# A change to a kernel

A Trainium2 kernel in raw Bass. Each change is traced through the code before it is run; then its result is given, and at the end why.

## The inputs

From the reference program:

~~~python
D_MODEL = 1024
BATCH = 1
SEQ = 1024
DEPTH = 1
PLE_DIM = 256
EPS = 1e-6
GLA_HEADS = 4
GLA_DK = 64
GLA_DV = 128
GLA_RANK = 16
GLA_TAU = 16.0
GLA_CHUNK = 64
GLA_WIDTH = GLA_HEADS * GLA_DV
NSA_HEADS = 8
NSA_KV_HEADS = 2
NSA_GROUP = NSA_HEADS // NSA_KV_HEADS
NSA_DH = 64
NSA_WIDTH = NSA_HEADS * NSA_DH
NSA_KVW = NSA_KV_HEADS * NSA_DH
CMP_LEN = 32
CMP_STRIDE = 16
CMP_HIDDEN = 2 * NSA_DH
SLC_BLOCK = 64
SLC_TOPN = 16
WINDOW = 512
Q_BLOCK = 128
N_BRANCH = 3
ROPE_THETA = 500000.0
ROPE_DIM = NSA_DH // 4
MIX_WIDTH = GLA_WIDTH + NSA_WIDTH
SPLIT_SIZES = [
    GLA_HEADS * GLA_DK,
    GLA_HEADS * GLA_DK,
    GLA_WIDTH,
    GLA_RANK,
    GLA_WIDTH,
    NSA_WIDTH,
    NSA_KVW, NSA_KVW,
    NSA_KVW, NSA_KVW,
    NSA_KVW, NSA_KVW,
    NSA_HEADS * N_BRANCH,
    NSA_WIDTH,
]
IN_WIDTH = int(sum(SPLIT_SIZES))
SPLIT_POINTS = [int(v) for v in np.cumsum(SPLIT_SIZES)[:-1]]
kernel_name = "hymba_gla_nsa_sandwich_ple"
_drawn_inputs = setup_inputs
def setup_inputs(seed: int = 0) -> dict:
    key = jax.random.key(seed)
    ks = jax.random.split(key, 24)
    f32 = jnp.float32
    def nrm(k, shape, scale):
        return jax.random.normal(k, shape, f32) * scale
    def gain(k, shape):
        return 1.0 + 0.01 * jax.random.normal(k, shape, f32)
    L = DEPTH
    return {
        "x": nrm(ks[0], (BATCH, SEQ, D_MODEL), 1.0),
        "p": nrm(ks[1], (DEPTH, BATCH, SEQ, PLE_DIM), 1.0),
        "pre_norm": gain(ks[2], (L, D_MODEL)),
        "w_in": nrm(ks[3], (L, D_MODEL, IN_WIDTH), D_MODEL ** -0.5),
        "gla_a_up": nrm(ks[4], (L, GLA_RANK, GLA_HEADS * GLA_DK), GLA_RANK ** -0.5),
        "gla_a_bias": nrm(ks[5], (L, GLA_HEADS * GLA_DK), 0.1),
        "gla_out_norm": gain(ks[6], (L, GLA_DV)),
        "cmp_pos_k": nrm(ks[7], (L, CMP_LEN, NSA_DH), 0.02),
        "cmp_w1_k": nrm(ks[8], (L, CMP_LEN * NSA_DH, CMP_HIDDEN), (CMP_LEN * NSA_DH) ** -0.5),
        "cmp_w2_k": nrm(ks[9], (L, CMP_HIDDEN, NSA_DH), CMP_HIDDEN ** -0.5),
        "cmp_pos_v": nrm(ks[10], (L, CMP_LEN, NSA_DH), 0.02),
        "cmp_w1_v": nrm(ks[11], (L, CMP_LEN * NSA_DH, CMP_HIDDEN), (CMP_LEN * NSA_DH) ** -0.5),
        "cmp_w2_v": nrm(ks[12], (L, CMP_HIDDEN, NSA_DH), CMP_HIDDEN ** -0.5),
        "w_out": nrm(ks[13], (L, MIX_WIDTH, D_MODEL), MIX_WIDTH ** -0.5),
        "post_norm": gain(ks[14], (L, D_MODEL)),
        "ple_proj": nrm(ks[15], (L, PLE_DIM, D_MODEL), PLE_DIM ** -0.5),
        "ple_gate": nrm(ks[16], (L, D_MODEL, D_MODEL), D_MODEL ** -0.5),
        "ple_norm": gain(ks[17], (L, D_MODEL)),
    }
def setup_inputs(seed=0):
    import zlib
    import numpy as np
    out = dict(_drawn_inputs(seed))
    spreads = {}
    factors = {'pre_norm': 4.432,
     'gla_out_norm': 46.924,
     'cmp_pos_k': 90.107,
     'cmp_pos_v': 157.159,
     'post_norm': 124.55,
     'ple_norm': 200.0,
     'gla_a_bias': 2.776}
    for name, (base, spread) in spreads.items():
        noise = np.random.default_rng([zlib.crc32(name.encode()), seed]).standard_normal(out[name].shape)
        drawn = base * np.exp(spread * noise) if base else spread * noise
        out[name] = __import__('jax').numpy.asarray(drawn.astype(out[name].dtype))
    for name, factor in factors.items():
        out[name] = (out[name] * factor).astype(out[name].dtype)
    return out
~~~

## The kernel

This version passes the check below. Parts that the changes do not touch are left out, as marked.

~~~python
from contextlib import ExitStack
import numpy as np
import concourse.bass as bass
from concourse import mybir
F32 = mybir.dt.float32
F32R = mybir.dt.float32r
BF16 = mybir.dt.bfloat16
U16 = mybir.dt.uint16
U32 = mybir.dt.uint32
ALU = mybir.AluOpType
ACT = mybir.ActivationFunctionType
FREE = mybir.AxisListType.X
P = 128
# ... lines 14 to 20 left out
CLEN, CSTR = 32, 16
# ... lines 22 to 39 left out
def shape_constants():
# ... lines 41 to 47 left out
    end = np.arange(P, dtype=np.float32) * CSTR + CLEN - 1
    angc = (end[:, None] * inv.astype(np.float32)).astype(np.float32)
# ... lines 50 to 66 left out
    for n, z in enumerate(LEVELS):
# ... lines 68 to 76 left out
def build_program(nc, a):
    chunks = chunk_plan()
    cidx = {c[0]: i for i, c in enumerate(chunks)}
# ... lines 80 to 167 left out
    XB = [sb(f"gla_x{i}", [P, 2, SEQ], F32, at) for i, at in enumerate((R7, R7 + 8192, R6))]
# ... lines 169 to 209 left out
    PSUM = ctx.enter_context(nc.psum_tensor("psum", [P, 8, 512], F32))
# ... lines 211 to 291 left out
    s_qtr = sem("qk_turned")
    s_qhi = sem("qk_hi")
    s_qlo = sem("qk_lo")
    s_qk = sem("scores")
# ... lines 296 to 345 left out
    def reader(c, b):
        name = chunks[c][0]
        if name in plain:
            return "A" if b % 2 == 0 else "D"
        return "A" if name in ("pgA", "pgB") else "D"
    order = [(c, b) for c in range(len(chunks)) for b in range(chunks[c][3])]
    read_count = {}
    n_read = {"A": 0, "D": 0}
# ... lines 354 to 357 left out
    def wait_read(eng, c, b):
        eng.wait_ge(s_eva if reader(c, b) == "A" else s_evd, read_count[c, b])
    def wait_chunk_read(eng, c):
        last = {reader(c, b): b for b in range(chunks[c][3])}
        for b in last.values():
            wait_read(eng, c, b)
# ... lines 364 to 370 left out
    for c, k in piece:
        used_count.append((used_count[-1] if used_count else 0) + (c > 0 and k < final_piece(c)))
    def wait_used(eng, i):
        c, k = piece[i]
        if k < final_piece(c):
            eng.wait_ge(s_wused, used_count[i])
        elif k == chunks[c][2] - 1:
            eng.wait_ge(s_bank, bank0[c + 1])
        else:
            eng.wait_ge(s_bank, bank0[c] + 4)
    def normed(t):
        return TMP[:, t]
    def w_hi(i):
        if i < KD:
            return AGH[:, i]
        late = i - (len(piece) - 2)
        return Wh[:, i % SPLIT] if late < 0 else WX[:, late, 0]
    def w_lo(i):
        if i < KD:
            return AGL[:, i]
        late = i - (len(piece) - 2)
        return Wl[:, i % SPLIT] if late < 0 else WX[:, late, 1]
    def w_in(i):
        return AGR[:, i] if i < KD else raw[:, i % RAW]
    def wait_loaded(eng, i):
        if i < KD:
            eng.wait_ge(s_ag[[lo <= i < hi for lo, hi in LOADS].index(True)], 48)
        else:
            eng.wait_ge(s_raw[i % RAW], 16 * ((i - KD) // RAW + 1))
    def turned_parts(u):
        lo, hi = GROUPS[min(u // 4, 2)]
        ks = [2 * (u % 4), 2 * (u % 4) + 1] if u < KD else [u - KD]
        return [(k, lo, hi, bank(3 + u % 5)[:, n * 256:n * 256 + (hi - lo) * P]) for n, k in enumerate(ks)]
    def halves(ap, z, first):
        v = ap.rearrange("p c (n z) -> p (c n) z", z=z)
        return v[:, :, 0:z // 2] if first else v[:, :, z // 2:z]
    def level_bank(lev, half, par):
        return 4 * (lev % 3 == 1 or lev == 6) + 2 * half + par
    qorder = ((3, 2, 1, 0, 4, 5, 6, 7), (7, 0, 6, 1, 5, 2, 4, 3))
    EARLY = 4
    TRING, ORING = 2, 2
    steps = [(kv, qt, br) for kv in range(NKV) for qt in qorder[kv] for br in range(3)]
    def head_column(g):
        return (g % 2 * 2 + g // 2) * P
    def span(qt, br):
        if br == 0:
            return 0, NCMP
        n = qt + 1 if br == 1 else min(qt + 1, WT)
        return (qt + 1 - n) * P, n * P
    units = []
    first_unit = []
    for s, (kv, qt, br) in enumerate(steps):
        first_unit.append(len(units))
        units += [(s, i) for i in range(-(-span(qt, br)[1] // P))]
    first_unit.append(len(units))
    scaler = ("P", "APAP", "VPAP")
    events, event_of = [], {}
    for s_, (kv_, qt_, br_) in enumerate(steps):
        for g_ in range(GRP if br_ else 1):
            event_of[s_, g_] = len(events)
            events.append((s_, g_))
    def masked_count(s, g):
        return sum(1 for t, h in events[:event_of[s, g] + 1] if steps[t][2])
    def turned_width(s):
        return GRP * P if steps[s][2] else 2 * P
    def compressed_count(s):
        return s // 3 + 1
    def bank_pair(s, g):
        return event_of[s, g] % 2 * 2
    def pair_freed(s, g):
        return events[event_of[s, g] - 2] if event_of[s, g] >= 2 else None
    def scores_at(s, g):
        nk = span(*steps[s][1:])[1]
        first = 128 if nk == 640 else 0
        b = bank_pair(s, g)
        return PSUM[:, b:b + 2].rearrange("p a b -> p (a b)")[:, first:first + nk], 512 - first
    def scaled_count(e, s):
        return sum(scaler[br].count(e) for _, _, br in steps[:s + 1])
    stacks = [("q", h, 0) for h in range(4)] + [("c", 0, 0)] + [("k", h, 0) for h in (0, 2, 1, 3)] \
        + [("q", 0, 1), ("k", 0, 1), ("q", 1, 1), ("k", 2, 1), ("q", 2, 1), ("k", 1, 1), ("q", 3, 1), ("k", 3, 1)]
    first_half, soon = 9, 13
    stack_bank = [4, 5, 0, 2, 4, 5, 4, 5, 4] + [5, 4, 5, 4] + [1, 3, 1, 3]
# ... lines 453 to 458 stand in the diff
        late = EARLY <= s // 3 < EARLY + 2 and s % 3 == 1
        return first_unit[s - 5 + late]
    def stacks_needed(step):
        kv, qt, br = step
        if qt >= NT // 2:
            return len(stacks) if kv else soon
        last = [("q", 2 * kv + 1, 0), ("c", 0, 0) if br == 0 else ("k", (br - 1) * NKV + kv, 0)]
        return max(stacks.index(x) for x in last) + 1
    def attention_timeline():
        ops, after = {}, {}
        for k in range(KD):
            if k >= 2:
                ops["gate_hi", k] = "A", 630, 5
                after["gate_hi", k] = [("gate_mm", k - 3)]
                ops["gate_lo", k] = "G", 1310, 0
                after["gate_lo", k] = [("gate_hi", k)]
            if k < WHOLE:
                ops["gate_mm", k] = "P", 2880, 5
                after["gate_mm", k] = [("gate_lo", k)]
        for b in range(4):
            ops["gate_end", b] = "P", 680 * (KD - WHOLE) + 160, 5
            after["gate_end", b] = [("gate_lo", KD - 1)]
            ops["gate_z", b] = "V", 690, 0
            after["gate_z", b] = [("gate_end", b)]
            ops["first_mul", b] = "V", 680, 100
            after["first_mul", b] = []
            ops["gate_mul", b] = "V", 680, 0
            after["gate_mul", b] = [("gate_sig", 0), ("gate_z", 3)]
        ops["gate_sig", 0] = "A", 5320, 0
        after["gate_sig", 0] = [("gate_z", 2), ("first_mul", 3)]
        for u, (kind, _, half) in enumerate(stacks):
            before = [v for v in range(u) if stack_bank[v] == stack_bank[u]]
            late = 16 if u >= soon else 0
            ops["stack_turn", u] = "P", {"q": 600, "k": 1100, "c": 450}[kind], late
            after["stack_turn", u] = [("stack_lo", v) for v in before[-1:]]
            if u in stack_piece:
                after["stack_turn", u] += [("gate_mm", stack_piece[u])]
            elif half:
                after["stack_turn", u] += [("gate_end", 3), ("gate_z", gate_bank["nzB"].index(stack_bank[u]))]
            ops["stack_hi", u] = "A", {"q": 1200, "k": 600, "c": 280}[kind], late
            after["stack_hi", u] = [("stack_turn", u)]
            ops["stack_lo", u] = "V", {"q": 1390, "k": 690, "c": 290}[kind], late
            after["stack_lo", u] = [("stack_hi", u)]
        for s, step in enumerate(steps):
            nk = span(*step[1:])[1]
            freed = pair_freed(s, 0)
            after_pair = lambda f: [] if f is None else [("mask_max", GRP * f[0] + f[1]) if steps[f[0]][2] else ("csum", f[0])]
            reuse = ("turn", buffer_free(s) - 1)
            if step[2] == 0:
                ops["cscore", s] = "P", 600, s
                after["cscore", s] = after_pair(freed) + [("stack_lo", stacks_needed(step) - 1)]
                for kind, eng, dur, *deps in (("csum", "V", 680, ("cscore", s), reuse), ("cmask", "G", 670, ("csum", s)),
                                              ("cmax", "V", 400, ("cmask", s)), ("csub", "G", 610, ("cmax", s)),
                                              ("cexp", "A", 410, ("csub", s)), ("gate", "V", 620, ("cexp", s)),
                                              ("gates", "G", 200, ("gate", s)), ("cscale", "G", 610, ("gates", s))):
                    ops[kind, s] = eng, dur, s
                    after[kind, s] = deps + [("gate_mul", 3)] * (s == 3 * EARLY)
                continue
            for g in range(GRP):
                n = GRP * s + g
                ops["score", n] = "P", 0.86 * nk + 290, s
                after["score", n] = after_pair(pair_freed(s, g)) + [("stack_lo", stacks_needed(step) - 1)]
                ops["mask_max", n] = "V", 1.04 * nk + 158, s
                after["mask_max", n] = [("score", n), reuse]
                ops["exponent", n] = "A", 0.845 * nk + 375, s
                after["exponent", n] = [("mask_max", n)]
                e = scaler[step[2]][g]
                ops["scale" + e, n] = e if e != "P" else "G", {"V": 0.7, "A": 0.84, "P": 2.5}[e] * nk + {"V": 210, "A": 285, "P": 285}[e], s
                after["scale" + e, n] = [("gates", s)]
            ops["gate", s] = "V", 173, s
            after["gate", s] = [("exponent", GRP * s + GRP - 1)]
            ops["gates", s] = "G", 200, s
            after["gates", s] = [("gate", s)]
        for u, (s, i) in enumerate(units):
            j = s // 3
            few = steps[s][2] == 0
            ops["turn", u] = "P", 380 if few else 600, s
            after["turn", u] = ([("scale" + scaler[steps[s][2]][g], GRP * s + g) for g in range(GRP)]
                                if steps[s][2] else [("cscale", s)]) + [("low", u - TRING), ("stack_lo", soon - 1)]
            ops["high", u] = "A", 384 if few else 597, s
            after["high", u] = [("turn", u), ("values", u - 4)] + [("gate_lo", KD - 1) if u < 3 else ("gate_end", 3)] * (u < 4)
            ops["low", u] = "V", 418 if few else 686, s
            after["low", u] = [("high", u)] + [("gate_end", 3)] * (u < 4)
            ops["values", u] = "P", 690, s
            after["values", u] = [("low", u), ("output", j - ORING), ("gate_z", j if j < ORING else 3)]
        for j in range(2 * NT):
            ops["half", j] = "A", 600, 3 * j + 2
            after["half", j] = [("values", first_unit[3 * j + 3] - 1), ("output", j - 1)]
            ops["output", j] = "V", 1300, 3 * j + 2
            after["output", j] = [("half", j), ("gate_mul", 3)]
        kinds = ["values", "half", "output", "low", "high", "turn", "gate", "gates", "cmax", "cexp", "csub", "cmask", "cscale", "scaleV", "scaleA", "scaleP",
                 "exponent", "csum", "mask_max", "cscore", "score", "gate_z", "gate_mul", "first_mul", "gate_sig", "stack_lo", "stack_hi", "stack_turn",
# ... lines 551 to 561 stand in the diff
                e = ops[op][0]
                rest[op] = ops[op][1] + max([remaining(u) + hand.get(e + ops[u][0], 0) for u in users[op]], default=0)
# ... lines 564 to 590 stand in the diff
    def probs(s):
        kv, qt, br = steps[s]
        if br == 2 and s // 3 < EARLY:
            return PSL[:, (s // 3) % 2, :, 512:1024]
        return (PCM, PSL, PWN)[br][:, (s // 3) % 2]
    block = ctx.enter_context(nc.Block())
    @block.sync
    def _(sp):
        sp.dma_start(CT[:], a["consts"]).then_inc(s_const, 16)
        sp.dma_start(gpre[:], a["pre_norm"][0].rearrange("(k p) -> p k", p=P),
                     allow_slow_non_contiguous=True).then_inc(s_const, 16)
        def load_x(t):
            sp.dma_start(XN[:, t], a["x"][0, t * P:(t + 1) * P, :]).then_inc(s_x[t], 16)
        def load_rank_pieces(n):
            lo, hi = LOADS[n]
            rows, w = slice(lo * P, hi * P), a["w_in"][0]
            for at, col, size in ((0, NG_, 32), (32, GA, RANK), (48, NKC, 256)):
                sp.dma_start(AGR[:, lo:hi, at:at + size],
                             w[rows, col:col + size].rearrange("(k p) c -> p k c", p=P)).then_inc(s_ag[n], 16)
        def load_piece(i):
            c, k = piece[i]
            name = chunks[c][0]
            if i >= KD + RAW:
                sp.wait_ge(s_wlo, i - RAW + 1)
            dst, s_in = raw[:, i % RAW], s_raw[i % RAW]
            if name in wide:
                k, half = divmod(k, 2)
            rows = slice(k * P, (k + 1) * P)
            w = a["w_in"][0]
            if name[:2] in ("wo", "pg", "pp"):
                w = {"wo": a["w_out"], "pg": a["ple_gate"], "pp": a["ple_proj"]}[name[:2]][0]
                col = 512 * half
            else:
                col = {"gqk": GQ, "gv": GV_, "kv3": NKS, "nq": NQ_, "gz": GZ_, "nzA": NZ_, "nzB": NZ_}[name]
            sp.dma_start(dst, w[rows, col:col + 512]).then_inc(s_in, 16)
        load_x(0)
        load_x(1)
        for n in range(len(LOADS)):
            load_rank_pieces(n)
        for t in range(2, NT):
            load_x(t)
        sp.dma_start(GAU[32:32 + RANK, :], a["gla_a_up"][0]).then_inc(s_gau, 16)
        sp.dma_start(GBI[:], a["gla_a_bias"][0].rearrange("(c p) -> p c", p=P),
                     allow_slow_non_contiguous=True).then_inc(s_gau, 16)
        for i in range(KD, KD + RAW):
            load_piece(i)
        sp.wait_ge(s_wlo, KD)
        for n, (w1, w2, pe) in enumerate((("cmp_w1_k", "cmp_w2_k", "cmp_pos_k"),
                                          ("cmp_w1_v", "cmp_w2_v", "cmp_pos_v"))):
            for l in range(16):
                sp.dma_start(W1[:, n, l], a[w1][0, l * P:(l + 1) * P, :]).then_inc(s_small, 16)
            sp.dma_start(W2[:, n], a[w2][0]).then_inc(s_small, 16)
            sp.dma_start(PB[:, n], a[pe][0].rearrange("(l a) d -> (a d) l", a=2),
                         allow_slow_non_contiguous=True).then_inc(s_small, 16)
        sp.dma_start(GGN[:], a["gla_out_norm"][0].partition_broadcast(P)).then_inc(s_small, 16)
        for i in range(KD + RAW, piece0[cidx["woA"]]):
            load_piece(i)
            if i == piece0[cidx["gqk"]] + 6:
                sp.wait_ge(s_rt, 2)
                sp.dma_start(rrow, RT[0:1, :]).then_inc(s_rst, 16)
            if i == piece0[cidx["nzA"]] + 5:
                sp.wait_ge(s_o, NT)
                sp.wait_ge(s_rst, 16)
                sp.dma_start(RTZ[:], rrow[0].partition_broadcast(P)).then_inc(s_rtz, 16)
            if i == piece0[cidx["gv"]] + 4:
                sp.wait_ge(s_la, 4)
                sp.wait_ge(s_gtr, 1)
                sp.dma_start(GM[:], a["gla_masks"].rearrange("p (l j) -> p l j", j=P)).then_inc(s_gm, 16)
            if i == piece0[cidx["nzB"]] + 4:
                sp.wait_ge(s_qtr, 4)
                sp.dma_start(MK[:], a["masks"]).then_inc(s_mk, 16)
        sp.wait_ge(s_pv, len(units))
        for i in range(piece0[cidx["woA"]], len(piece)):
            load_piece(i)
            n = i - piece0[cidx["woA"]] - RAW
            if n == 0:
                sp.dma_start(PR[:], a["p"][0, 0].rearrange("(t p) d -> p t d", p=P)).then_inc(s_pin, 16)
            elif 0 < n <= NT:
                sp.dma_start(H[:, n - 1], a["x"][0, (n - 1) * P:n * P, :]).then_inc(s_h, 16)
            elif n == NT + 1:
# ... lines 671 to 686 left out
    def _(pe):
# ... lines 688 to 696 left out
        def project_rank(group, k):
# ... lines 698 to 701 left out
            for m, (c0, c1) in enumerate(CUTS):
# ... lines 703 to 712 left out
        def keep_busy(n):
            for _ in range(n):
                pe.matmul(bank(0)[:, 0:256], ident, CT[:, 0:256], start=True, stop=True)
        keep_busy(4)
        for t in range(2):
            pe.wait_ge(s_x[t], 16)
            for u in range(4):
                for k, _, _, out in turned_parts(u):
# ... lines 721 to 745 left out
        def project(name, tokens, ready=None, begin=0, first_order=None, between={}):
            c = cidx[name]
            _, moving, kt, banks, _ = chunks[c]
            cuts = [(m * P, (m + 1) * P) for m in range(4)]
            for k in range(kt):
# ... lines 751 to 756 left out
                for b in range(4 * col, 4 * col + 4) if name in wide else range(banks):
# ... lines 758 to 773 left out
                    for n, (lhs, rhs) in enumerate(ops):
# ... lines 775 to 805 left out
        def compressed():
            pe.wait_ge(s_ch, 1)
            for n in range(2):
                for kv in range(NKV):
                    mm = pe.matmul(bank(4 + n)[0:NCMP, kv * DH:(kv + 1) * DH], HCT[:, n, kv * 64:kv * 64 + NCMP],
                                   W2[:, n], start=True, stop=True)
            for kv in range(NKV):
                mm = pe.matmul(bank(5)[64:64 + NCMP, kv * DH:(kv + 1) * DH], HCT[:, 1, kv * 64:kv * 64 + NCMP],
# ... lines 814 to 952 left out
        def stack_turn(u):
            kind, h, half = stacks[u]
# ... lines 955 to 972 left out
            if kind == "c":
                for kv in range(NKV):
                    for r in (slice(0, 64), slice(64, 128)):
                        mm = pe.matmul(bank(stack_bank[u])[r, kv * 64:kv * 64 + NCMP], KCN[0:NCMP, kv],
# ... lines 977 to 984 left out
        def compressed_scores(s):
            kv, qt, _ = steps[s]
            wait_pair(s, 0)
            pe.wait_ge(s_qlo, stacks_needed(steps[s]))
            for g in range(GRP):
                mm = pe.matmul(bank(bank_pair(s, 0))[:, g * P:(g + 1) * P], QS[:, kv * GRP + g, qt * P:(qt + 1) * P],
                               KC[:, kv].rearrange("p a j -> p (a j)"), start=True, stop=True)
            mm.then_inc(s_cqk, 1)
        def scores(n):
            s, g = divmod(n, GRP)
            kv, qt, br = steps[s]
# ... lines 996 to 999 left out
            lhs = QS[:, kv * GRP + g, qt * P:(qt + 1) * P]
            out, cut = scores_at(s, g)
            for c0, c1 in ((0, min(cut, nk)), (cut, nk)):
                if c0 < c1:
                    ks = slice(k0 + c0, k0 + c1)
                    h = (br - 1) * NKV + kv
# ... lines 1006 to 1008 left out
        def turn(u):
            s, i = units[u]
            kv, qt, br = steps[s]
            if i == 0:
                for e in sorted(set(scaler[br])):
# ... lines 1014 to 1016 left out
            else:
                pe.wait_ge(s_qlo, soon)
# ... lines 1019 to 1028 left out
        def values(u):
            s, i = units[u]
            kv, qt, br = steps[s]
            first = br == 0
            last = u + 1 == len(units) or (units[u + 1][0] // 3 != s // 3)
            j = s // 3
            if first and j >= ORING:
                pe.wait_ge(s_oev, j - ORING + 1)
            elif first:
                wait_read(pe, cidx["nzB"], gate_bank["nzB"].index(6 + j))
            pe.wait_ge(s_plo, u + 1)
            out = bank(6 + j % ORING)
            if br == 0:
                for par in range(2):
                    cols = slice(256 * par, 256 * par + 256)
                    pe.matmul(out[:, cols], VC[:, kv, par], PTh[:, u % 4, 0:256], start=(par == 0), stop=False)
                    mm = pe.matmul(out[:, cols], VC[:, kv, par], PTl[:, u % 4, 0:256], start=False, stop=False)
                mm.then_inc(s_pv, 1)
                return
            v = VS[:, span(qt, br)[0] // P + i, br - 1, kv]
            pe.matmul(out, v, PTh[:, u % 4], start=False, stop=False)
            pe.matmul(out, v, PTl[:, u % 4], start=False, stop=last).then_inc(s_pv, 1)
        for kind, n in timeline:
# ... lines 1052 to 1057 left out
            elif kind == "values":
                values(n)
# ... lines 1060 to 1122 left out
    def _(act):
# ... lines 1124 to 1169 left out
        def read_out(c, banks=None):
            name = chunks[c][0]
            for b in banks or range(chunks[c][3]):
                ps, done = bank(b), bank0[c] + b + 1
                mine = reader(c, b) == "A"
# ... lines 1175 to 1256 left out
        def split_chunk(name, between, start=0):
            c = cidx[name]
            for k in range(start, chunks[c][2]):
                split_hi(piece0[c] + k)
                for job in between.get(k, ()):
# ... lines 1262 to 1296 left out
        def stack_hi(u):
            kind, h, half = stacks[u]
# ... lines 1299 to 1309 left out
        def exponent(n):
            s, g = divmod(n, GRP)
            kv, qt, br = steps[s]
# ... lines 1313 to 1342 left out
        for kind, n in timeline:
# ... lines 1344 to 1368 left out
        def output_work(name, between, start=0):
            c = cidx[name]
            for k in range(start, chunks[c][2]):
                split_hi(piece0[c] + k)
                for job in between.get(k, ()):
# ... lines 1374 to 1411 left out
    def _(pool):
# ... lines 1413 to 1462 left out
        def gates(s):
            kv, qt, br = steps[s]
            n = slice(GRP * s, GRP * s + GRP)
            pool.wait_ge(s_rcp, s + 1)
            pool.tensor_tensor(RG[:, n], RG[:, n], GT[:, qt, kv * GRP:(kv + 1) * GRP, br], ALU.mult).then_inc(s_rg, 1)
# ... lines 1468 to 1478 left out
        for kind, n in timeline:
# ... lines 1480 to 1517 left out
    def _(dve):
# ... lines 1519 to 1554 left out
        def read_out(c, banks=None):
            name = chunks[c][0]
            for b in banks or range(chunks[c][3]):
                ps, done = bank(b), bank0[c] + b + 1
                mine = reader(c, b) == "D"
                if not mine:
                    continue
                if name in plain:
                    dve.wait_ge(s_bank, done)
                    if name in ("gv", "nq"):
                        out = GV[:, b] if name == "gv" else NQ[:, b].rearrange("p h d -> p (h d)")
                        dve.tensor_scalar(out, ps, st[:, 2, b:b + 1], None, ALU.mult).then_inc(s_evd, 1)
                        continue
# ... lines 1568 to 1582 left out
                elif name == "ag":
# ... lines 1584 to 1587 left out
                    if m == 0:
                        dve.tensor_tensor(AG[0:48, cols], ps[0:48], RT[0:48, cols], ALU.mult).then_inc(s_evd, 1)
                        continue
                    for kv in range(NKV):
                        r = slice(64 * kv, 64 * kv + 64)
                        ins = dve.tensor_tensor(DC[0:64, m - 1, kv, cols], ps[r], RT[r, cols], ALU.mult)
# ... lines 1594 to 1790 left out
        def stack_lo(u):
            kind, h, half = stacks[u]
# ... lines 1793 to 1827 left out
        def mask_max(n):
            s, g = divmod(n, GRP)
            kv, qt, br = steps[s]
# ... lines 1831 to 1838 left out
        def gate_over_sum(s):
            kv, qt, br = steps[s]
# ... lines 1841 to 1862 left out
        def output_tile(j):
            kv, qt, _ = steps[3 * j]
# ... lines 1865 to 1875 left out
            z = NZ[:, 2 * kv:2 * kv + 2, qt * P:(qt + 1) * P]
            dve.tensor_tensor(z, z, OT[:], ALU.mult).then_inc(s_nend, 1)
        for kind, n in timeline:
# ... lines 1879 to 1986 left out
~~~

## The check

Each version is built for the chip and then run in the instruction-level simulator with its race detector on. The run must end, and the outputs must be finite and agree with the reference within bounds. A version can fail by a data race, a semaphore race, a deadlock, NaN or inf, wrong values, a read of memory that it has not written, or a refusal by the build. The simulator fills memory that was never written with NaN and refuses most reads of bytes that still belong to an earlier tile. The race detector takes semaphore waits and drains, with what follows from them, as order. Queue order serves between TensorE's matmuls and transposes, except in the row-tile case below; on another engine it does not order a compute instruction's write after an earlier compute instruction's read, whatever the distance. It also counts as data races, when nothing orders them, two engines on one PSUM bank and 32-partition quadrant, reads included; two matmuls from different row tiles of one tiling mode into one bank and quadrant; and two Pool instructions in which different Q7 cores both read or both write the same 16 partitions, the cores being counted from each operand's start partition. A wait on an engine's compute instruction covers its earlier compute instructions. Most reads of SBUF or PSUM bytes last written under another tensor's name are refused, padding included.

## Change 1, to the kernel above

~~~diff
--- before.py
+++ after.py
@@ -453,6 +453,7 @@
     stack_piece = {9: 1, 10: 1, 11: 3, 12: 3}
     gate_bank = {"nzA": (1, 3, 0, 2), "nzB": (6, 7, 1, 3)}
     WHOLE = 5
+    ROUNDS = 8
     def buffer_free(s):
         if s < 6:
             return 0
@@ -551,11 +552,11 @@
                  "gate_lo", "gate_hi", "gate_mm", "gate_end"]
         overlap = {"P": 162, "V": 83, "A": 103, "G": 28}
         hand = {"PV": 37, "PA": 36, "VP": 55, "AP": 55, "GP": 80, "AV": 32, "VA": 35, "VG": 80, "AG": 80, "GV": 60, "GA": 60}
+        after = {op: [d for d in after[op] if d in ops] for op in ops}
         users = {op: [] for op in ops}
         for op in ops:
             for d in after[op]:
-                if d in ops:
-                    users[d].append(op)
+                users[d].append(op)
         rest = {}
         def remaining(op):
             if op not in rest:
@@ -564,27 +565,36 @@
             return rest[op]
         for op in reversed(list(ops)):
             remaining(op)
-        queue = {k: sorted(n for kind, n in ops if kind == k) for k in kinds}
-        free, end, line = {"P": 0, "V": 3000, "A": 3000, "G": 0}, {}, []
-        while len(line) < len(ops):
-            best = None
-            for rank, kind in enumerate(kinds):
-                if not queue[kind]:
-                    continue
-                op = kind, queue[kind][0]
-                deps = [d for d in after[op] if d in ops]
-                if any(d not in end for d in deps):
-                    continue
-                eng, dur, s = ops[op]
-                start = max([free[eng] - overlap[eng]] + [end[d] + hand.get(ops[d][0] + eng, 0) for d in deps])
-                key = (start - 0.002 * rest[op], start, s, rank)
-                if best is None or key < best[0]:
-                    best = key, op
-            (_, start, _, _), op = best
-            eng, dur, _ = ops[op]
-            free[eng] = end[op] = start + dur
-            queue[op[0]].pop(0)
-            line.append(op)
+        def lay(backwards, rank, weight):
+            needs = users if backwards else after
+            queue = {k: sorted((n for kind, n in ops if kind == k), reverse=backwards) for k in kinds}
+            free, end, line = {} if backwards else {"V": 3000, "A": 3000}, {}, []
+            while len(line) < len(ops):
+                best = None
+                for kind in kinds:
+                    op = kind, queue[kind][0] if queue[kind] else None
+                    if op[1] is None or any(d not in end for d in needs[op]):
+                        continue
+                    eng = ops[op][0]
+                    start = max([free.get(eng, 0) - overlap[eng]]
+                                + [end[d] + hand.get(eng + ops[d][0] if backwards else ops[d][0] + eng, 0)
+                                   for d in needs[op]])
+                    key = start + weight * rank[op], start
+                    if best is None or key < best[0]:
+                        best = key, op
+                (_, start), op = best
+                free[ops[op][0]] = end[op] = start + ops[op][1]
+                queue[op[0]].pop(0)
+                line.append(op)
+            return end, line
+        end, line = lay(False, {op: -rest[op] for op in ops}, 0.002)
+        shortest = max(end.values()), line
+        for _ in range(ROUNDS):
+            back, _ = lay(True, {op: -end[op] for op in ops}, 0.02)
+            whole = max(back.values())
+            end, line = lay(False, {op: whole - back[op] for op in ops}, 0.02)
+            shortest = min(shortest, (max(end.values()), line), key=lambda x: x[0])
+        line = shortest[1]
         return line
     timeline = attention_timeline()
     scaled = {"V": s_normd, "A": s_norma, "P": s_norm}
~~~

### Trace

1. Hunks, in order.
 - Hunk 1 adds `ROUNDS = 8`.
 - Hunk 2 filters `after` once to the keys in `ops` and drops the inner `if d in ops`.
 - Hunk 3 replaces the greedy list builder with `lay(backwards, rank, weight)`. It is called once forwards, then in eight backward and forward pairs, and the shortest line is kept.
 - No tile, bank, semaphore, shape or instruction is edited. The touched object is `timeline`, which each compute engine walks with `for kind, n in timeline`. The order of kinds on each of their queues can therefore change, and with it the time at which PSUM banks 0 to 7 and the probability buffers are used.

2. Is the filtered `after` the same relation? `rest` uses only `users`, and formerly `users` took `d` only when `d in ops`. The old scheduler filtered again with `deps = [d for d in after[op] if d in ops]`. Entries such as `("low", -2)`, `("values", -4)`, `("gate_mm", 5)` and `("turn", -1)` vanished before and vanish now. The relation is identical.

3. Does the Python run? `op = kind, queue[kind][0] if queue[kind] else None` parses as a pair whose second part is the conditional. Index 0 is not None, so `op[1] is None` skips only empty queues, and the `or` stops `needs[op]` from being read for those. `free.get(eng, 0)` serves P and G in the forward pass and all four engines backwards. The key is two numbers, and `(_, start), op = best` matches it. `lay` reads `users`, `after`, `ops` and `kinds`, all bound earlier. Its own `end` is local, so the outer `end` is not disturbed.

4. Can a pass get stuck with `best` None? The forward constraints are the `after` edges plus ascending order within each kind. The old pass completed under the same constraints, so their union has no cycle. The backward pass uses `users` and descending order, which is that graph reversed. An acyclic graph always has an available last node, and it is the head of its own kind's queue because the kind chain is part of the graph. All nine forward lines are topological orders.

5. Is the sign of the rank right? The first call uses `start + 0.002 * -rest`, the old leading key, but ties no longer consult `s` before kind order. In later rounds `back[op]` is an end in reversed time, so `whole - back[op]` is an approximate latest start. A smaller rank goes first. The backward call uses `-end[op]`, which favours late operations. Both are sensible, and a poor round only loses the `min`.

6. Can the new interleaving deadlock? An engine blocks only on waits. `values(u)` waits `s_plo >= u + 1`, modelled by `("low", u)`. For u = 0 the bank also needs its nzB read, modelled by `gate_z`. For j = 2 it waits `s_oev >= 1`, modelled by `("output", 0)`. For j = 15 it waits 14, modelled by `("output", 13)`. `gates(s)` waits `s_rcp >= s + 1`, modelled by `("gate", s)` with `gate` ascending. These waits point backwards in any topological line.

7. Do score banks survive? `event_of % 2 * 2` gives bank pairs 0-1 and 2-3. Event e depends on the release of e-2: `mask_max` for a masked step, `csum` for a compressed one. Compressed and masked scores signal separately (`s_cqk` is printed for the first), and `masked_count` and `compressed_count` are separate counts. Moving `cscore` against `score` keeps the modelled pair condition. The first event, on banks 0-1, needs `stack_lo` 4, which follows `stack_lo` 2 and 3 on banks 0 and 2.

8. Do late stacks collide? Stacks 13 to 16 use banks 1, 3, 1, 3. Scores with nk at most 512 stay in the low bank of a pair; 640 keys start at column 128 and reach the high bank, and 1024 keys fill both. For kv = 0 and qt = 4, `stacks_needed` is `soon` = 13, so steps 12 to 23 may use banks 1 and 3 without a modelled dependence on stacks 13 to 16. `stack_turn` 13 likewise has no modelled dependence on `mask_max`. The weight of 0.02 can delay these turns, since their consumers begin at step 24. The Trainium skill's PSUM page says two engines on one bank and quadrant collide, reads included, so waits are required if they mix. The old model labelled these stacks with step 16, inside that range, so a mixture was foreseen. The deciding waits in `stack_turn` and `wait_pair` are left out, so this stays an open exposure.

9. Is a shared count order-dependent? `scaler[0]` is "P", so `scaled_count("P", s)` adds compressed scaling to `scaleP`: 1 after step 0, 3 after step 1, 5 after step 2, 6 after step 3. `cscale` and `scaleP` are separate kinds. If `cscale` 3 overtook the last `scaleP` of step 2, the value 5 could arrive early. `cscale` 3 needs `gates` 3, after `gates` 2, which already frees both step-2 Pool scales. The latter also have the earlier backward deadline, since `turn` ascends. For step 1 against step 0, `cscale` 0 becomes available first. The preference is strong but not an edge, and the full order cannot be computed here.

10. Do buffers rotate safely? `PTh[:, u % 4]` for u = 4 reuses slot 0 after `values` 0, modelled in `high`; the last unit follows the same distance. Probability slot reuse is modelled by `("turn", buffer_free(s) - 1)` in `csum` and `mask_max`. Output banks 6 and 7 are covered in step 6. `RG[:, n]` has its own four columns per step.

11. Weighing. The scheduler terminates and gives legal orders, and every printed wait looks backwards in them. The riskiest changed access is a late stack in bank 1 or 3 beside a score wider than 512; its closing line is unseen, though the step-16 label suggests provision for it. The shared P count comes next and is held by `gates` order and deadlines. Neither is shown to break, so the forecast is a pass with real doubt. A failure would most likely be a PSUM or probability-buffer data race.

Verdict before the run: it passes the check (chance of passing: 64 in 100).

### Result

The version failed with a data race.

~~~text
PsumBankConflict: PSUM bank conflict (core 0): Activation READ(psum) and the earlier PE WRITE(psum) both use PSUM bank 3, partitions 0-31, and nothing orders them: the earlier instruction is PE instruction #2279 and engine Activation is only synchronized with PE instructions through #2273.
Prior Instruction I-3277 :  PE Matmult out=[dt.float32@psum_set+1536:[[4096, 128], [1, 384]]] in=[dt.float32r@kT_115_set+1536:[[8192, 128], [1, 384]], dt.float32r@qT_hi_lo_114_set+768:[[8192, 128], [1, 128]]] start_tensor_calc=False stop_tensor_calc=True tile_size=(128, 128) tile_position=(0, 0)  update:S[scores]++1
Current Instruction I-6612 : ACT Activation wait:S[qk_turned]>=17 out=[dt.float32r@kT_115_set+6656:[[8192, 128], [1, 512]]] in=[dt.float32@psum_set+1536:[[4096, 128], [1, 512]], 0, 1, 0] func=ActivationFunctionType.Copy  update:S[qk_hi]++1
~~~

## Trying a fix

Step 8 left this fault open. PE #2279 writes 384 columns of bank 3, a score with half-0 queries; Activation waits only for `S[qk_turned]>=17`, reaching #2273, before reading stack 16 there. `stacks_needed` gives kv 0 `soon` = 13; it must give all 17.

~~~diff
--- before.py
+++ after.py
@@ -463,5 +463,5 @@
         kv, qt, br = step
         if qt >= NT // 2:
-            return len(stacks) if kv else soon
+            return len(stacks)
         last = [("q", 2 * kv + 1, 0), ("c", 0, 0) if br == 0 else ("k", (br - 1) * NKV + kv, 0)]
         return max(stacks.index(x) for x in last) + 1
~~~

Every score of steps 12 to 23 now follows `stack_lo` 16 in the model, and compressed scores also wait for `s_qlo` 17; masked scores likely use the same function. Scores before step 12 have nk at most 512 and stay off banks 1 and 3, so both directions close. The new edges lead back only to gate work, so no modelled cycle appears. Remaining risks are a left-out wait in `stack_turn` tied to later steps, and the shared Pool count. Chance of passing: 77 in 100.

The patched version passed the check.

The run confirms the ordering for the simulated schedule; the patched version was not run on a chip. "half-0 queries" is false: 768 = 6·128 is query tile 6, in the second half. The forecast's "likely" about masked scores guesses at left-out lines. The patch cures the race. The compressed score of step 12 uses only bank 0, so holding it back gives up some allowed overlap; the later ones already follow masked scores that need the late stacks read.

## Why change 1 failed

The deciding rule is that two engines on one PSUM bank and 32-partition quadrant need an order between them, whichever addresses they touch; the Trainium skill's PSUM page says so. Before the change these banks were protected likely only by where the greedy list put the late turns among the wide scores, with the order that other waits then implied. A chip would be harmed too: a collision, or the stack's values overwritten before they were read.

The trace in hindsight. Step 8 reached the place and went wrong in its closing. It stated that steps 12 to 23 "may use banks 1 and 3 without a modelled dependence on stacks 13 to 16", then left the matter open for `stack_turn` and `wait_pair`. Step 11 took the step-16 label, `late = 16`, as a sign of "provision" and forecast a pass. That label is the third field of `ops`. The old scheduler used it only to break ties, and the new key drops it altogether, as step 5 half noticed.

The printed model allowed a firmer suspicion for a turn followed by a score, though the wait in `scores` itself is left out. `pair_freed` names only earlier score events, and `stacks_needed` asks for too few stacks. The exact new order is laborious to compute, but the missing edge is not.

A detail of step 2 is false too: `("gate_mm", 5)` is no entry of the old `after`, since `gate_hi` looks back to `gate_mm` 4 at most. Its conclusion that the relation is identical stands.

The trace's second suspicion, the shared count of step 9, was not shown by any run. Its lines are unchanged in the patched version, which passed.

To carry over. When a change reorders a generated schedule, check for each PSUM bank and quadrant that two engines use that semaphore waits, with what follows from them, order both directions of reuse, and that the schedule's dependences place each wait after what it waits for. A tie-break label or the old order is no protection.
